# Two-matmul split products in the seven-product FFN up-projection, with accumulating-DMA recombination and a resized activation pool

A Trainium2 kernel in Tile, reviewed for correctness before it was run.

## The reference

~~~python
import math
import jax, jax.numpy as jnp
from jax import lax
import numpy as np
D_MODEL = 2048
BATCH = 1
SEQ = 512
DEPTH = 1
RG_WIDTH = D_MODEL // 2
RG_BLOCKS = 16
RG_BLOCK_DIM = RG_WIDTH // RG_BLOCKS
RG_CONV = 4
RG_C = 8.0
ATTN_HEADS = 8
ATTN_HEAD_DIM = 64
ATTN_V_DIM = 2 * ATTN_HEAD_DIM
ATTN_QK_WIDTH = ATTN_HEADS * 2 * ATTN_HEAD_DIM
ATTN_WIDTH = ATTN_HEADS * ATTN_V_DIM
MIX_WIDTH = RG_WIDTH + ATTN_WIDTH
IN_WIDTH = 2 * RG_WIDTH + 2 * ATTN_QK_WIDTH + ATTN_WIDTH
IN_SPLITS = (RG_WIDTH, 2 * RG_WIDTH, 2 * RG_WIDTH + ATTN_QK_WIDTH, 2 * RG_WIDTH + 2 * ATTN_QK_WIDTH)
D_FF = 5632
FFN_CONV = 3
Q_BLOCK = 128
DEEPNORM_ALPHA = (2.0 * DEPTH) ** 0.25
DEEPNORM_BETA = (8.0 * DEPTH) ** -0.25
LN_EPS = 1e-5
RMS_EPS = 1e-5
kernel_name = "hymba_rglru_diffattn_alibi_convffn_deepnorm"
def _layernorm(x, g, b):
    xf = x.astype(jnp.float32)
    mu = jnp.mean(xf, axis=-1, keepdims=True)
    var = jnp.mean(jnp.square(xf - mu), axis=-1, keepdims=True)
    y = (xf - mu) * lax.rsqrt(var + LN_EPS) * g.astype(jnp.float32) + b.astype(jnp.float32)
    return y.astype(x.dtype)
def _causal_dwconv(x, w, b):
    K = w.shape[0]
    S = x.shape[1]
    xp = jnp.pad(x, ((0, 0), (K - 1, 0), (0, 0)))
    out = xp[:, 0:S] * w[0]
    for k in range(1, K):
        out = out + xp[:, k:k + S] * w[k]
    return out + b
def _lru_combine(left, right):
    a_l, b_l = left
    a_r, b_r = right
    return a_l * a_r, a_r * b_l + b_r
def _rglru_group(rg_x, rg_gate, conv_w, conv_b, wa, ba, wx, bx, lam):
    B, S, _ = rg_x.shape
    u = _causal_dwconv(rg_x, conv_w, conv_b)
    ub = u.reshape(B, S, RG_BLOCKS, RG_BLOCK_DIM)
    r = jax.nn.sigmoid(jnp.einsum('bsgi,gij->bsgj', ub, wa).reshape(B, S, RG_WIDTH) + ba)
    ig = jax.nn.sigmoid(jnp.einsum('bsgi,gij->bsgj', ub, wx).reshape(B, S, RG_WIDTH) + bx)
    log_a = RG_C * r.astype(jnp.float32) * jax.nn.log_sigmoid(lam.astype(jnp.float32))
    a = jnp.exp(log_a)
    mult = jnp.sqrt(-jnp.expm1(2.0 * log_a))
    bterm = mult * (ig * u).astype(jnp.float32)
    _, h = lax.associative_scan(_lru_combine, (a, bterm), axis=1)
    return h.astype(rg_x.dtype) * jax.nn.gelu(rg_gate)
def _diff_attn_group(q, k, v, layer_idx, lq1, lk1, lq2, lk2, subln_g):
    B, S, _ = q.shape
    H, d, V = ATTN_HEADS, ATTN_HEAD_DIM, ATTN_V_DIM
    kh = k.reshape(B, S, H, 2, d)
    vh = v.reshape(B, S, H, V)
    lam_init = 0.8 - 0.6 * math.exp(-0.3 * layer_idx)
    lam = (jnp.exp(jnp.sum(lq1.astype(jnp.float32) * lk1.astype(jnp.float32)))
           - jnp.exp(jnp.sum(lq2.astype(jnp.float32) * lk2.astype(jnp.float32))) + lam_init)
    slopes = jnp.exp2(-8.0 * jnp.arange(1, H + 1, dtype=jnp.float32) / H)
    scale = d ** -0.5
    nb = S // Q_BLOCK
    qb = q.reshape(B, nb, Q_BLOCK, H, 2, d).transpose(1, 0, 2, 3, 4, 5)
    starts = jnp.arange(nb, dtype=jnp.int32) * Q_BLOCK
    kpos = jnp.arange(S, dtype=jnp.int32)
    neg = jnp.finfo(jnp.float32).min
    def block(args):
        q_blk, start = args
        qpos = start + jnp.arange(Q_BLOCK, dtype=jnp.int32)
        dist = qpos[:, None] - kpos[None, :]
        bias = -slopes[:, None, None] * dist.astype(jnp.float32)[None]
        bias = jnp.where((dist >= 0)[None], bias, neg)
        s = jnp.einsum('bqhcd,bkhcd->bhcqk', q_blk, kh,
                       preferred_element_type=jnp.float32) * scale + bias[None, :, None]
        p = jax.nn.softmax(s, axis=-1)
        wgt = p[:, :, 0] - lam * p[:, :, 1]
        return jnp.einsum('bhqk,bkhv->bqhv', wgt.astype(vh.dtype), vh)
    o = lax.map(block, (qb, starts))
    o = o.transpose(1, 0, 2, 3, 4).reshape(B, S, H, V)
    of = o.astype(jnp.float32)
    of = of * lax.rsqrt(jnp.mean(jnp.square(of), axis=-1, keepdims=True) + RMS_EPS)
    of = of * subln_g.astype(jnp.float32) * (1.0 - lam_init)
    return of.astype(q.dtype).reshape(B, S, ATTN_WIDTH)
def setup_inputs(seed: int = 0) -> dict:
    key = jax.random.key(seed)
    ks = jax.random.split(key, 24)
    f32 = jnp.float32
    nrm = lambda k, shape, s: jax.random.normal(k, shape, f32) * s
    a0 = jax.random.uniform(ks[9], (DEPTH, RG_WIDTH), f32, minval=0.9, maxval=0.999)
    return {
        "x": jax.random.normal(ks[0], (BATCH, SEQ, D_MODEL), f32),
        "w_in": nrm(ks[1], (DEPTH, D_MODEL, IN_WIDTH), D_MODEL ** -0.5),
        "rg_conv_w": nrm(ks[2], (DEPTH, RG_CONV, RG_WIDTH), RG_CONV ** -0.5),
        "rg_conv_b": nrm(ks[3], (DEPTH, RG_WIDTH), 0.01),
        "rg_gate_a_w": nrm(ks[4], (DEPTH, RG_BLOCKS, RG_BLOCK_DIM, RG_BLOCK_DIM), RG_BLOCK_DIM ** -0.5),
        "rg_gate_a_b": nrm(ks[5], (DEPTH, RG_WIDTH), 0.01),
        "rg_gate_x_w": nrm(ks[6], (DEPTH, RG_BLOCKS, RG_BLOCK_DIM, RG_BLOCK_DIM), RG_BLOCK_DIM ** -0.5),
        "rg_gate_x_b": nrm(ks[7], (DEPTH, RG_WIDTH), 0.01),
        "rg_lambda": jnp.log(a0) - jnp.log1p(-a0),
        "lam_q1": nrm(ks[10], (DEPTH, ATTN_HEAD_DIM), 0.1),
        "lam_k1": nrm(ks[11], (DEPTH, ATTN_HEAD_DIM), 0.1),
        "lam_q2": nrm(ks[12], (DEPTH, ATTN_HEAD_DIM), 0.1),
        "lam_k2": nrm(ks[13], (DEPTH, ATTN_HEAD_DIM), 0.1),
        "subln_g": 1.0 + nrm(ks[14], (DEPTH, ATTN_V_DIM), 0.02),
        "w_out": nrm(ks[15], (DEPTH, MIX_WIDTH, D_MODEL), MIX_WIDTH ** -0.5 * DEEPNORM_BETA),
        "ln_mix_g": 1.0 + nrm(ks[16], (DEPTH, D_MODEL), 0.02),
        "ln_mix_b": nrm(ks[17], (DEPTH, D_MODEL), 0.02),
        "w_up": nrm(ks[18], (DEPTH, D_MODEL, 2 * D_FF), D_MODEL ** -0.5),
        "ffn_conv_w": nrm(ks[19], (DEPTH, FFN_CONV, 2 * D_FF), FFN_CONV ** -0.5),
        "ffn_conv_b": nrm(ks[20], (DEPTH, 2 * D_FF), 0.01),
        "w_down": nrm(ks[21], (DEPTH, D_FF, D_MODEL), D_FF ** -0.5 * DEEPNORM_BETA),
        "ln_ffn_g": 1.0 + nrm(ks[22], (DEPTH, D_MODEL), 0.02),
        "ln_ffn_b": nrm(ks[23], (DEPTH, D_MODEL), 0.02),
    }
def reference(x, w_in, rg_conv_w, rg_conv_b, rg_gate_a_w, rg_gate_a_b, rg_gate_x_w, rg_gate_x_b,
              rg_lambda, lam_q1, lam_k1, lam_q2, lam_k2, subln_g, w_out, ln_mix_g, ln_mix_b,
              w_up, ffn_conv_w, ffn_conv_b, w_down, ln_ffn_g, ln_ffn_b):
    for i in range(DEPTH):
        proj = jnp.einsum('bsd,de->bse', x, w_in[i])
        rg_x, rg_gate, q, k, v = jnp.split(proj, IN_SPLITS, axis=-1)
        rg_out = _rglru_group(rg_x, rg_gate, rg_conv_w[i], rg_conv_b[i], rg_gate_a_w[i],
                              rg_gate_a_b[i], rg_gate_x_w[i], rg_gate_x_b[i], rg_lambda[i])
        at_out = _diff_attn_group(q, k, v, i, lam_q1[i], lam_k1[i], lam_q2[i], lam_k2[i], subln_g[i])
        mix = jnp.einsum('bsm,md->bsd', jnp.concatenate([rg_out, at_out], axis=-1), w_out[i])
        x = _layernorm(DEEPNORM_ALPHA * x + mix, ln_mix_g[i], ln_mix_b[i])
        hu = _causal_dwconv(jnp.einsum('bsd,df->bsf', x, w_up[i]), ffn_conv_w[i], ffn_conv_b[i])
        g, u = jnp.split(hu, 2, axis=-1)
        ffn = jnp.einsum('bsf,fd->bsd', jax.nn.gelu(g) * u, w_down[i])
        x = _layernorm(DEEPNORM_ALPHA * x + ffn, ln_ffn_g[i], ln_ffn_b[i])
    return x
_drawn_inputs = setup_inputs
def setup_inputs(seed=0):
    import zlib
    import numpy as np
    out = dict(_drawn_inputs(seed))
    spreads = {}
    factors = {'rg_conv_b': 23.838,
     'rg_gate_a_b': 200.0,
     'rg_gate_x_b': 187.259,
     'lam_q1': 8.0,
     'subln_g': 8.0,
     'ln_mix_g': 2.768,
     'ln_mix_b': 2.697,
     'ffn_conv_b': 8.0,
     'ln_ffn_g': 22.619,
     'ln_ffn_b': 23.016,
     'rg_gate_a_w': 3.454}
    for name, (base, spread) in spreads.items():
        noise = np.random.default_rng([zlib.crc32(name.encode()), seed]).standard_normal(out[name].shape)
        drawn = base * np.exp(spread * noise) if base else spread * noise
        out[name] = __import__('jax').numpy.asarray(drawn.astype(out[name].dtype))
    for name, factor in factors.items():
        out[name] = (out[name] * factor).astype(out[name].dtype)
    return out
~~~

## The kernel before

This version passed the check below.

~~~python
import math
from contextlib import ExitStack
import concourse.bass as bass
import concourse.tile as tile
from concourse import mybir
from concourse._compat import with_exitstack
from concourse.bass_utils import run_bass_kernel_spmd as _run
from concourse.masks import make_identity
F32 = mybir.dt.float32
F32R = mybir.dt.float32r
AF = mybir.ActivationFunctionType
ALU = mybir.AluOpType
PSUM = bass.MemoryType.PSUM
P = 128
S = 512
D = 2048
KT = D // P
RG = 1024
RGT = RG // P
H = 8
DH = 64
QB = S // P
DFF = 5632
FT = DFF // P
CHUNKS = [20, 20, 4]
ALPHA = 2.0 ** 0.25
LN_EPS = 1e-5
RMS_EPS = 1e-5
LAM_INIT = 0.8 - 0.6 * math.exp(-0.3 * 0)
NEG = -3.4028234663852886e38
C_CONVW = 0
C_CONVB = C_CONVW + RGT * 4
C_BA = C_CONVB + RGT
C_BX = C_BA + RGT
C_LAM = C_BX + RGT
C_SUB = C_LAM + RGT
C_G1 = C_SUB + 1
C_B1 = C_G1 + KT
C_G2 = C_B1 + KT
C_B2 = C_G2 + KT
C_FW = C_B2 + KT
C_FB = C_FW + 2 * FT * 3
C_LQ = C_FB + 2 * FT
NC_ = C_LQ + 4 * DH
A_BUFS = 62
T_BUFS = 12
RAW_BUFS = 3
RAW_UP = 6
W_BUFS = 3
TK = 0.65
LAG = 5.0
WARM = 7
HALF = S // 2
AHEAD = 5
PLAN = [
    ("v", 0), ("qk", 0), ("x", 0), ("x", 1), ("rec", 0), ("qk", 1), ("g", 0), ("g", 1),
    ("qk", 2), ("x", 2), ("x", 3), ("rec", 1), ("qk", 3), ("g", 2), ("g", 3),
    ("v", 1), ("qk", 4), ("x", 4), ("x", 5), ("rec", 2), ("qk", 5), ("x", 6), ("x", 7),
    ("rec", 3), ("qk", 6), ("qk", 7), ("g", 4), ("g", 5), ("g", 6), ("g", 7),
]
PLAIN = 4
PRODUCTS = ["p1", "p5", "p6", "p2", "p7", "p3", "p4"]
POOL_DT = [2, 5, 8, 11, 14]
DVE_DT = [3, 7, 11, 15]
ORDER = [8, 9, 10, 11, 12, 13, 0, 1, 2, 3, 4, 5, 14, 15, 6, 7]
def f32(ap):
    return ap.bitcast(F32)
@with_exitstack
def trunk_kernel(ctx, tc, xT, w_qkg, w_v, gate_w, w_out0, w_out, w_up0, w_up, w_down, consts, out):
    nc = tc.nc
    const = ctx.enter_context(tc.tile_pool(name="const", bufs=1))
    wp = ctx.enter_context(tc.tile_pool(name="wp", bufs=1))
    act = ctx.enter_context(tc.tile_pool(name="act", bufs=1))
    tmp = ctx.enter_context(tc.tile_pool(name="tmp", bufs=1))
    early = ctx.enter_context(ExitStack())
    rawp = early.enter_context(tc.tile_pool(name="rawp", bufs=1))
    att = early.enter_context(tc.tile_pool(name="att", bufs=1))
    dram = ctx.enter_context(tc.tile_pool(name="dram", bufs=1, space=bass.MemoryType.DRAM))
    psum = ctx.enter_context(tc.tile_pool(name="psum", bufs=1, space=PSUM))
    def bank():
        return psum.tile([P, S], F32, tag="ps", bufs=8, name="ps")
    def a_tile(dt=F32R, name="a"):
        return act.tile([P, S], dt, tag="a", bufs=A_BUFS, name=name)
    def t_tile(dt=F32, name="t"):
        return tmp.tile([P, S], dt, tag="t", bufs=T_BUFS, name=name)
    def small(n, name="sm"):
        return tmp.tile([P, n], F32, tag="sm", bufs=16, name=name, padded_shape=[P, 8])
    def split(src, hi=None, lo=None, mk=a_tile):
        hi = mk(F32R, "hi") if hi is None else hi
        lo = mk(F32R, "lo") if lo is None else lo
        nc.scalar.activation(hi, src, AF.Copy)
        nc.vector.tensor_tensor(lo, src, f32(hi), ALU.subtract)
        return hi, lo
    def mm3(ps, w, x, first, last, onto=False):
        for n, (a, b) in enumerate(((w[0], x[0]), (w[0], x[1]), (w[1], x[0]))):
            nc.tensor.matmul(
                ps, a, b, start=first and n == 0, stop=last and n == 2, skip_group_check=onto
            )
    clock = [0.0]
    side = []
    def spawn(gen, delay):
        side.append([clock[0] + delay, gen])
    def tick(us):
        clock[0] += us
        for task in list(side):
            while task[0] <= clock[0]:
                try:
                    task[0] = clock[0] + next(task[1])
                except StopIteration:
                    side.remove(task)
                    break
    class Weights:
        def __init__(self):
            self.srcs, self.raws, self.parts = [], [], []
            self.pool, self.bufs, self.hold = rawp, RAW_BUFS, False
        def push(self, srcs, keep=False):
            self.srcs.extend((src, keep) for src in srcs)
        def push_tile(self, w, keep=False):
            self.push([w[:, n * 1024 : (n + 1) * 1024] for n in range(2)], keep)
        def raw(self):
            return self.pool.tile([P, 1024], F32, tag="raw", bufs=self.bufs, name="raw")
        def pair(self):
            return [
                wp.tile([P, 1024], F32R, tag=f"w{z}", bufs=W_BUFS, name=f"w{z}") for z in ("hi", "lo")
            ]
        def load(self, upto=RAW_BUFS):
            while self.srcs and len(self.raws) < upto and not self.hold:
                raw = self.raw()
                src, keep = self.srcs.pop(0)
                n = src.shape[-1]
                nc.sync.dma_start(raw[:, :n], src)
                self.raws.append((raw, n, keep))
        def split(self):
            raw, n, keep = self.raws.pop(0)
            halves = []
            if not keep:
                pair = self.pair()
            for i in range(n // 512):
                c = slice(i * 512, (i + 1) * 512)
                to = [None, None] if keep else [z[:, c] for z in pair]
                halves.append(split(raw[:, c], *to))
            self.parts.append(halves)
        def take(self):
            self.load()
            while self.raws and len(self.parts) < 2:
                self.split()
                self.load()
            return self.parts.pop(0)
    W = Weights()
    cst = const.tile([P, NC_], F32, name="cst")
    def col(i, n=1):
        return cst[:, i : i + n]
    ident = const.tile([P, P], F32, name="ident")
    ones = const.tile([P, P], F32, name="ones")
    ones_r = const.tile([P, P], F32R, name="ones_r")
    eps_ln = const.tile([P, 1], F32, name="eps_ln")
    eps_rms = const.tile([P, 1], F32, name="eps_rms")
    ndist = const.tile([P, S + P], F32, name="ndist")
    nlam = const.tile([P, 1], F32, name="nlam")
    subg = const.tile([P, 1], F32, name="subg")
    c8 = const.tile([P, RGT], F32, name="c8")
    nc8 = const.tile([P, RGT], F32, name="nc8")
    def constants():
        make_identity(nc, ident)
        nc.vector.memset(ones, 1.0)
        nc.vector.tensor_copy(ones_r, ones)
        nc.vector.memset(eps_ln, LN_EPS)
        nc.vector.memset(eps_rms, RMS_EPS)
        ndi = t_tile(mybir.dt.int32, "ndi")
        nc.gpsimd.iota(ndi, pattern=[[1, S]], base=-(S - P), channel_multiplier=-1)
        nc.gpsimd.tensor_copy(ndist[:, :S], ndi)
        nc.gpsimd.memset(ndist[:, S:], NEG)
        nc.gpsimd.affine_select(
            out=ndist[:, S - P : S],
            in_=ndist[:, S - P : S],
            compare_op=ALU.is_ge,
            fill=NEG,
            base=0,
            pattern=[[-1, P]],
            channel_multiplier=1,
        )
        lam_p = small(2, "lam_p")
        lprod = t_tile(F32, "lprod")
        for i in range(2):
            o = C_LQ + 2 * i * DH
            nc.vector.tensor_tensor(
                lprod[:, i * DH : (i + 1) * DH], col(o, DH), col(o + DH, DH), ALU.mult
            )
            nc.vector.reduce_sum(
                lam_p[:, i : i + 1], lprod[:, i * DH : (i + 1) * DH], axis=mybir.AxisListType.X
            )
        lam_e = small(2, "lam_e")
        nc.scalar.activation(lam_e, lam_p, AF.Exp)
        nc.vector.tensor_tensor(nlam, lam_e[:, 1:2], lam_e[:, 0:1], ALU.subtract)
        nc.vector.tensor_scalar_add(nlam, nlam, -LAM_INIT)
        nc.vector.tensor_scalar_mul(subg, col(C_SUB), 1.0 - LAM_INIT)
        lam = col(C_LAM, RGT)
        labs = small(RGT, "labs")
        nc.scalar.activation(labs, lam, AF.Abs)
        u = small(RGT, "u")
        nc.scalar.activation(u, labs, AF.Exp, scale=-1.0)
        den = small(RGT, "den")
        nc.vector.tensor_scalar_add(den, u, 2.0)
        nc.vector.reciprocal(den, den)
        s_ = small(RGT, "s")
        nc.vector.tensor_tensor(s_, u, den, ALU.mult)
        s2 = small(RGT, "s2")
        nc.vector.tensor_tensor(s2, s_, s_, ALU.mult)
        poly = small(RGT, "poly")
        nc.vector.memset(poly, 1.0 / 19.0)
        for k in range(17, 0, -2):
            nc.vector.tensor_tensor(poly, poly, s2, ALU.mult)
            nc.vector.tensor_scalar_add(poly, poly, 1.0 / k)
        nc.vector.tensor_tensor(poly, poly, s_, ALU.mult)
        lmin = small(RGT, "lmin")
        nc.vector.tensor_scalar(lmin, lam, 0.0, 8.0, ALU.min, ALU.mult)
        nc.vector.scalar_tensor_tensor(c8, poly, -16.0, lmin, ALU.mult, ALU.add)
        nc.vector.tensor_scalar_mul(nc8, c8, -1.0)
    mix = [None] * KT
    x = [None] * KT
    warm = t_tile(F32R, "warm")
    nc.vector.memset(f32(warm), 0.0)
    wps = bank()
    for _ in range(WARM):
        nc.tensor.matmul(wps, warm[:, :P], warm, start=True, stop=True)
    vt = [None] * QB
    def load_x(kt):
        if kt < KT:
            x[kt] = t_tile(F32, "xraw")
            nc.sync.dma_start(x[kt], xT[kt])
    def v_proj(n):
        pv = [bank() for _ in range(QB)]
        if n == 0:
            load_x(0)
            W.load(1)
            load_x(1)
            W.load(2)
            load_x(2)
            load_x(3)
            W.load(3)
        for unit in range(KT // 2):
            if n == 0:
                x[2 * unit] = split(x[2 * unit])
            parts = W.take()
            if n + unit == 0:
                parts += W.take()
            if n == 0:
                x[2 * unit + 1] = split(x[2 * unit + 1])
                load_x(2 * unit + 4)
                load_x(2 * unit + 5)
            for i in range(2):
                kt = 2 * unit + i
                for tt in range(QB):
                    xs = [z[:, tt * P : (tt + 1) * P] for z in x[kt]]
                    mm3(pv[tt], xs, parts[i], kt == 0, kt == KT - 1)
                tick(4 * TK)
            if n == 0 and unit == 0:
                nc.sync.dma_start(cst, consts)
            if n == 0 and unit == 4:
                constants()
        for tt in range(QB):
            vt[tt] = split(pv[tt])
    def proj():
        ps = bank()
        for half in range(2):
            parts = W.take()
            for kk in range(8):
                kt = half * 8 + kk
                hi, lo = parts[kk // 4]
                c = slice((kk % 4) * P, (kk % 4 + 1) * P)
                mm3(ps, (hi[:, c], lo[:, c]), x[kt], kt == 0, kt == KT - 1)
                if kt < KT - 1:
                    tick(TK)
        return ps
    def attention(h, q, k, v):
        bias = att.tile([P, S + P], F32, tag="bias", bufs=1, name="bias")
        nc.gpsimd.tensor_scalar(
            bias, ndist, float(2.0 ** (-8.0 * (h + 1) / H)), 0.0, ALU.mult, ALU.add
        )
        def scores(qb):
            L = max((qb + 1) * P, 256)
            off = (QB - 1 - qb) * P
            mx = small(2, "mx")
            sc = []
            for c in range(2):
                ps = bank()
                qs = q[c][:, qb * P : (qb + 1) * P]
                nc.tensor.matmul(ps[:, :L], qs, k[c][:, :L], start=True, stop=False)
                nc.tensor.matmul(ps[:, :L], qs, k[2 + c][:, :L], start=False, stop=True)
                s = t_tile(F32, "s")
                nc.vector.tensor_tensor_reduce(
                    s[:, :L], ps[:, :L], bias[:, off : off + L], scale=1.0, scalar=NEG,
                    op0=ALU.add, op1=ALU.max, accum_out=mx[:, c : c + 1],
                )
                sc.append(s)
            nmx = small(2, "nmx")
            nc.vector.tensor_scalar_mul(nmx, mx, -1.0)
            den = small(2, "den")
            for c in range(2):
                nc.scalar.activation(
                    sc[c][:, :L], sc[c][:, :L], AF.Exp, bias=nmx[:, c : c + 1],
                    accum_out=den[:, c : c + 1],
                )
            rec = small(2, "rec")
            nc.vector.reciprocal(rec, den)
            nc.vector.tensor_tensor(rec[:, 1:2], rec[:, 1:2], nlam, ALU.mult)
            L = (qb + 1) * P
            nc.vector.tensor_scalar_mul(sc[0][:, :L], sc[0][:, :L], rec[:, 0:1])
            nc.vector.scalar_tensor_tensor(
                sc[0][:, :L], sc[1][:, :L], rec[:, 1:2], sc[0][:, :L], ALU.mult, ALU.add
            )
            return sc[0]
        def turn(qb, w, wt):
            pt = bank()
            for kb in range(qb + 1):
                nc.tensor.transpose(
                    pt[:, kb * P : (kb + 1) * P], w[:, kb * P : (kb + 1) * P], ident
                )
            src = pt[:, : (qb + 1) * P].rearrange("p (b q) -> p b q", q=P)
            dst = slice((qb % 2) * P, (qb % 2 + 1) * P)
            hi, lo = (z[:, : qb + 1, dst] for z in wt)
            nc.scalar.activation(hi, src, AF.Copy)
            nc.vector.tensor_tensor(lo, src, f32(hi), ALU.subtract)
        def pair(pr):
            n = 2 * (pr + 1)
            return [
                att.tile([P, n, 2 * P], F32R, tag=f"wt{pr}", bufs=2, name="wt") for _ in range(2)
            ]
        def values(po, pr, wt):
            n = 2 * (pr + 1)
            for kb in range(n):
                vs = [z[:, (h % 4) * P : (h % 4 + 1) * P] for z in v[kb]]
                mm3(
                    po[:, pr * 2 * P : (pr + 1) * 2 * P], vs, [z[:, kb, :] for z in wt],
                    kb == 0, kb == n - 1,
                )
        po = None
        prev = scores(0)
        yield LAG
        for pr in range(2):
            wt = pair(pr)
            for z in wt:
                nc.gpsimd.memset(f32(z[:, 2 * pr + 1, :P]), 0.0)
            cur = scores(2 * pr + 1)
            turn(2 * pr, prev, wt)
            yield LAG
            if pr == 0:
                prev = scores(2)
            turn(2 * pr + 1, cur, wt)
            yield LAG
            if pr == 0:
                po = bank()
            values(po, pr, wt)
        sq = t_tile(F32, "sq")
        nc.scalar.activation(sq, po, AF.Square)
        sqs = split(sq, mk=t_tile)
        yield 4.0
        pss = bank()
        for i in range(2):
            nc.tensor.matmul(pss, ones_r, sqs[i], start=i == 0, stop=i == 1)
        rs = t_tile(F32, "rs")
        nc.scalar.activation(rs, pss, AF.Sqrt, scale=1.0 / P, bias=eps_rms)
        nc.vector.reciprocal(rs, rs)
        o = a_tile(F32, "mix")
        nc.vector.scalar_tensor_tensor(o, po, subg, rs, ALU.mult, ALU.mult)
        mix[RGT + h] = o
    def rg_in(j):
        ps = proj()
        uu = t_tile(F32, "uu")
        nc.scalar.activation(
            uu, ps, AF.Identity, scale=col(C_CONVW + 4 * j + 3), bias=col(C_CONVB + j)
        )
        for t in range(1, 4):
            nc.vector.scalar_tensor_tensor(
                uu[:, t:], ps[:, : S - t], col(C_CONVW + 4 * j + 3 - t), uu[:, t:],
                ALU.mult, ALU.add,
            )
        return uu, split(uu, mk=t_tile)
    def recurrence(j0, us, w):
        hi, lo = w
        gates = []
        for i, (uu, s) in enumerate(us):
            for g in range(2):
                c = slice((2 * i + g) * P, (2 * i + g + 1) * P)
                pg = bank()
                mm3(pg, (hi[:, c], lo[:, c]), s, True, True)
                gt = t_tile(F32, "gt")
                nc.scalar.activation(gt, pg, AF.Sigmoid, bias=col((C_BA, C_BX)[g] + j0 + i))
                gates.append(gt)
        ms, as_ = [], []
        for i in range(2):
            j, r = j0 + i, gates[2 * i]
            a = t_tile(F32, "a")
            nc.scalar.activation(a, r, AF.Exp, scale=c8[:, j : j + 1])
            nc.scalar.activation(r, r, AF.Tanh, scale=nc8[:, j : j + 1])
            as_.append(a)
        for i in range(2):
            uu, ig, r, a = us[i][0], gates[2 * i + 1], gates[2 * i], as_[i]
            nc.gpsimd.tensor_tensor(ig, ig, uu, ALU.mult)
            m = t_tile(F32, "m")
            nc.vector.tensor_tensor(m, a, a, ALU.mult)
            nc.vector.scalar_tensor_tensor(m, m, 1.0, r, ALU.add, ALU.mult)
            ms.append(m)
        for m in ms:
            nc.scalar.activation(m, m, AF.Sqrt)
        for i in range(2):
            nc.vector.tensor_tensor(ms[i], ms[i], gates[2 * i + 1], ALU.mult)
            hh = a_tile(F32, "hh")
            nc.vector.tensor_tensor_scan(hh, as_[i], ms[i], 0.0, ALU.mult, ALU.add)
            mix[j0 + i] = hh
        yield 0.0
    def rg_gate(j):
        ps = proj()
        g = t_tile(F32, "gg")
        nc.scalar.activation(g, ps, AF.Gelu_apprx_tanh)
        nc.vector.tensor_tensor(mix[j], mix[j], g, ALU.mult)
    def qk_of(h):
        comp = [slice(0, DH), slice(DH, P)]
        ps = proj()
        q = [a_tile(F32R, "q") for _ in range(2)]
        for c in range(2):
            own, other = comp[c], comp[1 - c]
            nc.scalar.activation(q[c][own], ps[own], AF.Copy, scale=DH**-0.5)
            nc.vector.scalar_tensor_tensor(
                q[c][other], ps[own], DH**-0.5, f32(q[c][own]), ALU.mult, ALU.subtract
            )
        ps = proj()
        k = [a_tile(F32R, "k") for _ in range(4)]
        for c in range(2):
            nc.gpsimd.memset(f32(k[2 + c][comp[1 - c]]), 0.0)
        for c in range(2):
            own, other = comp[c], comp[1 - c]
            split(ps[own], k[c][own], k[2 + c][own])
            nc.scalar.activation(k[c][other], ps[own], AF.Copy)
        spawn(attention(h, q, k, list(vt)), 6.5)
    for kind, i in PLAN:
        if kind == "v":
            if i == 0:
                W.push([w_v[0, 0, :, :512], w_v[0, 0, :, 512:]])
            W.push([w_v[i, u] for u in range(1 - i, KT // 2)])
        elif kind == "rec":
            W.push([gate_w[i]], keep=True)
        else:
            t = {"qk": 2 * i, "x": 2 * H + i, "g": 2 * H + RGT + i}[kind]
            for n in range(2 if kind == "qk" else 1):
                W.push_tile(w_qkg[t + n])
    W.push([w_out0[u] for u in range(KT // 4)])
    for dt in range(KT - 2):
        W.push_tile(w_out[dt], keep=dt == KT - 4)
    W.push([w_up0[u] for u in range(KT // 2)], keep=True)
    for i in range(2, PLAIN):
        for g in range(2):
            W.push_tile(w_up[2 * (i - 2) + g])
    ms = [None] * KT
    def split_mix():
        for i, f in enumerate(ORDER):
            while mix[f] is None:
                yield TK
            ms[i] = split(mix[f])
            yield 2 * TK
    us = {}
    for kind, i in PLAN:
        if kind == "v":
            v_proj(i)
        elif kind == "qk":
            qk_of(i)
        elif kind == "x":
            us[i] = rg_in(i)
        elif kind == "rec":
            spawn(recurrence(2 * i, [us.pop(2 * i), us.pop(2 * i + 1)], W.take()[0]), 4.0)
        else:
            if i == RGT - 2:
                spawn(split_mix(), 0.0)
            rg_gate(i)
        tick(TK)
    class Norm:
        def __init__(self):
            self.zs, self.qs = t_tile(F32, "zs"), t_tile(F32, "qs")
            self.m, self.r = t_tile(F32, "mean"), t_tile(F32, "rstd")
            self.ps = {}
        def shift(self, y):
            pc = bank()
            nc.tensor.matmul(pc, ones, y, start=True, stop=True)
            self.c = t_tile(F32, "shift")
            nc.scalar.activation(self.c, pc, AF.Copy, scale=1.0 / P)
        def add(self, j, y, tok=slice(0, S), eng=nc.gpsimd):
            zs, qs = self.zs[:, tok], self.qs[:, tok]
            if j == 0:
                nc.scalar.activation(qs, y, AF.Square)
                eng.tensor_copy(zs, y)
            else:
                sq = t_tile(F32, "sq")[:, tok]
                nc.scalar.activation(sq, y, AF.Square)
                (nc.vector if j == KT - 2 else eng).tensor_tensor(zs, zs, y, ALU.add)
                eng = nc.vector if j == KT - 2 else nc.gpsimd
                eng.tensor_tensor(qs, qs, sq, ALU.add)
        def sums(self, z, q, tok, first):
            if first:
                self.ps[tok.start] = bank()
            for i, t in enumerate((z, q)):
                nc.tensor.matmul(
                    self.ps[tok.start][:, i * HALF : (i + 1) * HALF], ones, t,
                    start=first and i == 0, stop=not first and i == 1,
                )
        def presum(self, tok):
            self.sums(self.zs[:, tok], self.qs[:, tok], tok, True)
        def last(self, y, tok):
            sq = t_tile(F32, "sq")[:, tok]
            nc.scalar.activation(sq, y, AF.Square)
            self.sums(y, sq, tok, False)
            ps = self.ps.pop(tok.start)
            m, r = self.m[:, tok], self.r[:, tok]
            nc.scalar.activation(r, ps[:, :HALF], AF.Square, scale=1.0 / D)
            nc.vector.tensor_scalar_mul(m, ps[:, :HALF], 1.0 / D)
            nc.vector.scalar_tensor_tensor(r, ps[:, HALF:], 1.0 / D, r, ALU.mult, ALU.subtract)
            nc.scalar.activation(r, r, AF.Sqrt, bias=eps_ln)
            nc.vector.reciprocal(r, r)
        def apply(self, y, tok, sub=nc.vector, mul=nc.vector):
            sub.tensor_tensor(y, y, self.m[:, tok], ALU.subtract)
            mul.tensor_tensor(y, y, self.r[:, tok], ALU.mult)
    halves = [slice(0, HALF), slice(HALF, S)]
    norm = Norm()
    ys, xrs, wl = [], [], []
    def residual(dt, ps):
        y = a_tile(F32, "y")
        nc.vector.scalar_tensor_tensor(y, xrs.pop(0), ALPHA, ps, ALU.mult, ALU.add)
        if dt == 0:
            norm.shift(y)
        nc.vector.tensor_tensor(y, y, norm.c, ALU.subtract)
        ys.append(y)
        norm.add(dt, y)
    for dt in range(KT):
        if dt == 3:
            W.hold = True
        if W.hold and not W.raws:
            assert not side
            early.close()
            W.pool = ctx.enter_context(tc.tile_pool(name="rawu", bufs=1))
            W.bufs, W.hold = RAW_UP, False
            W.load()
        xr = t_tile(F32, "xr")
        nc.sync.dma_start(xr, xT[dt])
        xrs.append(xr)
        if dt == 0:
            continue
        if dt == 1:
            pair = [bank(), bank()]
            for u in range(KT // 4):
                parts = W.take()
                for kk in range(4):
                    i = 4 * u + kk
                    tick(2 * TK)
                    assert ms[i] is not None
                    hi, lo = parts[kk // 2]
                    for o in range(2):
                        c = slice((kk % 2 * 2 + o) * P, (kk % 2 * 2 + o + 1) * P)
                        mm3(pair[o], (hi[:, c], lo[:, c]), ms[i], i == 0, i == KT - 1)
            for o in range(2):
                residual(o, pair[o])
            continue
        if dt >= KT - 2:
            wl.append([W.take(), W.take()])
            ys.append(a_tile(F32, "y"))
            continue
        ps = bank()
        for n in range(2):
            parts = W.take()
            for kk in range(8):
                i = n * 8 + kk
                hi, lo = parts[kk // 4]
                c = slice((kk % 4) * P, (kk % 4 + 1) * P)
                mm3(ps, (hi[:, c], lo[:, c]), ms[i], i == 0, i == KT - 1)
        residual(dt, ps)
    for tok in halves:
        for dt in range(KT - 2, KT):
            ps = bank()
            for i in range(KT):
                hi, lo = wl[dt - KT + 2][i // 8][i % 8 // 4]
                c = slice((i % 4) * P, (i % 4 + 1) * P)
                mm3(ps[:, tok], (hi[:, c], lo[:, c]), [z[:, tok] for z in ms[i]], i == 0, i == KT - 1)
                if dt == KT - 1 and i == 11:
                    norm.presum(tok)
            y = ys[dt][:, tok]
            nc.vector.scalar_tensor_tensor(
                y, xrs[dt - KT + 2][:, tok], ALPHA, ps[:, tok], ALU.mult, ALU.add
            )
            nc.vector.tensor_tensor(y, y, norm.c[:, tok], ALU.subtract)
            if dt < KT - 1:
                norm.add(dt, y, tok)
            else:
                norm.last(y, tok)
    x1 = [[None, None] for _ in range(KT)]
    x1d = dram.tile([KT, P, S], F32, name="x1d")
    hidd = dram.tile([FT, P, S], F32, name="hidd")
    ks = [k for j in range(KT // 2) for k in (j, j + KT // 2)]
    pu = [bank() for _ in range(4)]
    wu = [None] * KT
    def sides(z):
        return z[:, :HALF], z[:, HALF:]
    def up_first(n, tok):
        kt, h = ks[n], int(tok.start > 0)
        if wu[n] is None:
            wu[n : n + 2] = W.take()
        x1[kt][h] = a_tile(F32R, "x1")
        y = ys[kt][:, tok]
        norm.apply(y, tok, nc.gpsimd if h and n > 1 else nc.vector)
        nc.scalar.activation(y, y, AF.Identity, scale=col(C_G1 + kt), bias=col(C_B1 + kt))
        xs = split(y, *sides(x1[kt][h]))
        hi, lo = wu[n]
        for t in range(4):
            c = slice(t * P, (t + 1) * P)
            mm3(pu[t][:, tok], (hi[:, c], lo[:, c]), xs, n + h == 0, n == KT - 1 and h == 1)
        if h and n % 2:
            for k in (ks[n - 1], kt):
                nc.sync.dma_start(x1d[k], ys[k])
    for n in range(KT + AHEAD):
        if n < KT:
            up_first(n, halves[0])
        if n >= AHEAD:
            up_first(n - AHEAD, halves[1])
    form = {}
    def forms(j):
        a, b = ys[j], ys[j + KT // 2]
        sub = nc.gpsimd.tensor_tensor
        t14, t23 = t_tile(F32, "t14"), t_tile(F32, "t23")
        (t1, t4), (t2, t3) = sides(t14), sides(t23)
        (b11, b12), (b21, b22) = sides(a), sides(b)
        sub(t1, b12, b11, ALU.subtract)
        sub(t2, t1, b22, ALU.subtract)
        sub(t4, t2, b21, ALU.add)
        sub(t3, b22, b12, ALU.subtract)
        h14, l14 = a_tile(F32R, "hi"), a_tile(F32R, "lo")
        nc.scalar.activation(h14, t14, AF.Copy, scale=-1.0)
        nc.vector.scalar_tensor_tensor(l14, t14, -1.0, f32(h14), ALU.mult, ALU.subtract)
        h23, l23 = split(t23)
        form["p1", j], form["p2", j] = sides(x1[j][0]), sides(x1[j + KT // 2][0])
        form["p3", j] = sides(x1[j + KT // 2][1])
        form["p5", j], form["p4", j] = zip(sides(h14), sides(l14))
        form["p6", j], form["p7", j] = zip(sides(h23), sides(l23))
    def conv(t, src, ti, *ds):
        for d in ds:
            nc.vector.scalar_tensor_tensor(
                t[:, d:], src[:, : S - d], col(C_FW + 3 * ti + 2 - d), t[:, d:], ALU.mult, ALU.add
            )
    def tap(src, ti):
        t = t_tile(F32, "cv")
        nc.scalar.activation(t, src, AF.Identity, scale=col(C_FW + 3 * ti + 2), bias=col(C_FB + ti))
        return t
    def activate(i, pss):
        g, u = [tap(ps, 2 * i + n) for n, ps in enumerate(pss)]
        conv(g, pss[0], 2 * i, 1, 2)
        conv(u, pss[1], 2 * i + 1, 1, 2)
        nc.scalar.activation(g, g, AF.Gelu_apprx_tanh)
        nc.vector.tensor_tensor(g, g, u, ALU.mult)
        nc.sync.dma_start(hidd[i], g)
    class Pair:
        def __init__(self, i):
            self.i, self.raw, self.w = i, {}, {}
        def load(self, *names):
            for name in names:
                g, n = {"r21": (1, 0), "r22": (1, 1), "r11": (0, 0), "r12": (0, 1)}[name]
                raw = self.raw[name] = W.raw()
                nc.sync.dma_start(raw, w_up[2 * (self.i - 2) + g][:, n * 1024 : (n + 1) * 1024])
        def onto(self, name, src):
            g, n = src
            nc.gpsimd.dma_start(
                self.raw[name], w_up[2 * (self.i - 2) + g][:, n * 1024 : (n + 1) * 1024],
                accum_op=ALU.add,
            )
        def split(self, name, raw):
            self.w[name] = split(self.raw[raw], *W.pair())
        def before(self, at):
            add = nc.vector.tensor_tensor
            if at == -6:
                self.load("r21")
                self.onto("r21", (1, 1))
            elif at == -4:
                self.load("r11", "r12")
            elif at == -2:
                self.split("p1", "r11")
                s2 = self.raw["s2"] = W.raw()
                add(s2, self.raw["r21"], self.raw["r11"], ALU.add)
                self.onto("r11", (1, 0))
            elif at == -1:
                self.split("p5", "r21")
            elif at == 0:
                self.load("r22")
                self.split("p6", "s2")
            elif at == 1:
                self.split("p2", "r12")
            elif at == 2:
                add(self.raw["s2"], self.raw["s2"], self.raw["r12"], ALU.add)
                self.split("p7", "r11")
            elif at == 3:
                self.split("p3", "s2")
            elif at == 4:
                self.split("p4", "r22")
        def product(self, at):
            if at == 0:
                self.x, self.y, self.z = [bank()[:, :HALF] for _ in range(3)]
            name = PRODUCTS[at]
            ps = {"p5": self.y, "p3": self.y, "p2": self.z}.get(name, self.x)
            new = name in ("p1", "p5", "p2")
            hi, lo = self.w.pop(name)
            n = KT // 2
            for j in range(n):
                c = slice(j * P, (j + 1) * P)
                mm3(ps, (hi[:, c], lo[:, c]), form[name, j], new and j == 0, j == n - 1, not new)
        def early(self, at):
            copy, add = nc.scalar.activation, nc.vector.tensor_tensor
            a, b = slice(0, HALF), slice(HALF, S)
            if at == 1:
                self.cg = a_tile(F32, "cg")
                copy(self.cg[:, a], self.x, AF.Copy)
            elif at == 2:
                self.p5 = t_tile(F32, "p5")[:, :HALF]
                copy(self.p5, self.y, AF.Copy)
            elif at == 3:
                copy(self.cg[:, b], self.x, AF.Copy)
            elif at == 4:
                add(self.cg[:, a], self.cg[:, a], self.z, ALU.add)
            elif at == 5:
                self.cu = a_tile(F32, "cu")
                copy(self.cu[:, b], self.x, AF.Copy, scale=-1.0)
            elif at == 6:
                add(self.cg[:, b], self.cg[:, b], self.y, ALU.add)
                add(self.cu[:, b], self.cu[:, b], self.p5, ALU.subtract)
            elif at == 7:
                copy(self.cu[:, a], self.x, AF.Copy, scale=-1.0)
        def late(self, at):
            if at == 6:
                self.g = tap(self.cg, 2 * self.i)
                conv(self.g, self.cg, 2 * self.i, 1)
            elif at == 7:
                conv(self.g, self.cg, 2 * self.i, 2)
                self.u = tap(self.cu, 2 * self.i + 1)
            elif at == 8:
                conv(self.u, self.cu, 2 * self.i + 1, 1)
            elif at == 9:
                nc.scalar.activation(self.g, self.g, AF.Gelu_apprx_tanh)
            elif at == 10:
                conv(self.u, self.cu, 2 * self.i + 1, 2)
            elif at == 11:
                nc.vector.tensor_tensor(self.g, self.g, self.u, ALU.mult)
            elif at == 12:
                nc.sync.dma_start(hidd[self.i], self.g)
    pairs = [Pair(i) for i in range(PLAIN, FT)]
    NP = len(PRODUCTS)
    def step(k, what, *reach):
        for n, pair in enumerate(pairs):
            if k - NP * n in range(*reach):
                getattr(pair, what)(k - NP * n)
    activate(0, pu[:2])
    activate(1, pu[2:])
    j = 0
    for i in range(2, PLAIN):
        pss = []
        for g in range(2):
            ps = bank()
            for half in range(2):
                parts = W.take()
                left = 4 * (PLAIN - i) - 2 * g - half
                if left <= 6:
                    step(-left, "before", -6, 5)
                for kk in range(8):
                    kt = half * 8 + kk
                    hi, lo = parts[kk // 4]
                    c = slice((kk % 4) * P, (kk % 4 + 1) * P)
                    for h, tok in enumerate(halves):
                        mm3(
                            ps[:, tok], (hi[:, c], lo[:, c]), sides(x1[kt][h]),
                            kt + h == 0, kt == KT - 1 and h == 1,
                        )
                forms(j)
                j += 1
            pss.append(ps)
        activate(i, pss)
    W.push([w_down[n] for n in range(sum(CHUNKS[:-1]) * 2)])
    W.push([w_down[n] for n in range(sum(CHUNKS[:-1]) * 2, FT * 2)], keep=True)
    hid = {}
    def ready(upto):
        for i in range(len(hid), min(upto, FT)):
            t = t_tile(F32, "hid")
            nc.sync.dma_start(t, hidd[i])
            hid[i] = split(t)
    last = NP * len(pairs)
    for k in range(last):
        step(k, "early", 1, 8)
        step(k, "before", -6, 5)
        step(k, "late", 6, 13)
        step(k, "product", 0, NP)
        ready({last - 5: 4, last - 3: 12, last - 2: 16}.get(k, 0))
        if k == last - 4:
            W.load()
    for k in range(last, last + 6):
        step(k, "early", 1, 8)
        step(k, "late", 6, 13)
    def down_blocks():
        while True:
            for hi, lo in W.take():
                for n in range(4):
                    c = slice(n * P, (n + 1) * P)
                    yield hi[:, c], lo[:, c]
    acc, wd = [], down_blocks()
    norm2 = Norm()
    at = 0
    for c, n in enumerate(CHUNKS[:-1]):
        ready(at + n)
        for dt in range(KT):
            if c == 0:
                acc.append(a_tile(F32, "acc"))
                nc.sync.dma_start(acc[dt], x1d[dt])
            ps = bank()
            for kk in range(n):
                mm3(ps, next(wd), hid[at + kk], kk == 0, kk == n - 1)
                if dt == KT - 1 and kk:
                    ready(at + n + kk)
            nc.vector.scalar_tensor_tensor(
                acc[dt], acc[dt], 1.0 if c else ALPHA, ps, ALU.mult, ALU.add
            )
            if c == len(CHUNKS) - 2:
                if dt == 3:
                    norm2.shift(acc[0])
                for d in range(4) if dt == 3 else [dt] if dt > 3 else []:
                    nc.gpsimd.tensor_tensor(acc[d], acc[d], norm2.c, ALU.subtract)
        at += n
    CH = CHUNKS[-1]
    ready(FT)
    hs = [hid[FT - CH + k] for k in range(CH)]
    def finish(tok, dp):
        o = t_tile(F32, "o")
        for i in range(2):
            dt = 2 * dp + i
            y = acc[dt][:, tok]
            norm2.apply(y, tok, *[nc.gpsimd if dt in POOL_DT else nc.vector] * 2)
            oi, g, b = o[:, i * HALF : (i + 1) * HALF], col(C_G2 + dt), col(C_B2 + dt)
            if dt in DVE_DT:
                nc.vector.tensor_scalar(oi, y, g, b, ALU.mult, ALU.add)
            else:
                nc.scalar.activation(oi, y, AF.Identity, scale=g, bias=b)
        nc.sync.dma_start(out[:, 2 * dp : 2 * dp + 2, tok], o.rearrange("p (i t) -> p i t", i=2))
    wd = []
    for tok in halves:
        for dt in range(KT):
            if len(wd) <= dt:
                wd.extend(W.take())
            hi, lo = wd[dt]
            ps = bank()[:, tok]
            for kk in range(CH):
                cc = slice(kk * P, (kk + 1) * P)
                mm3(ps, (hi[:, cc], lo[:, cc]), [z[:, tok] for z in hs[kk]], kk == 0, kk == CH - 1)
            if dt == KT - 1:
                norm2.presum(tok)
            y = acc[dt][:, tok]
            nc.vector.tensor_tensor(y, y, ps, ALU.add)
            if dt < KT - 1:
                norm2.add(dt, y, tok, nc.vector)
            else:
                norm2.last(y, tok)
            if tok.start and dt % 2:
                finish(halves[0], dt // 2)
    for dp in range(KT // 2):
        finish(halves[1], dp)
_INS = ["xT", "w_qkg", "w_v", "gate_w", "w_out0", "w_out", "w_up0", "w_up", "w_down", "consts"]
def _layout(inputs):
    import numpy as np
    g = {k: np.asarray(v) for k, v in inputs.items()}
    f = np.float32
    def tiles(w, cols):
        k = w.shape[0] // P
        w = w.reshape(k, P, -1, P)
        return np.ascontiguousarray(w.transpose(2, 1, 0, 3)[cols]).reshape(len(cols), P, k * P)
    a = {}
    a["xT"] = np.ascontiguousarray(g["x"][0].T).reshape(KT, P, S)
    w = g["w_in"][0]
    rgx, rgg = list(range(0, 8)), list(range(8, 16))
    qk = [t for h in range(H) for t in (16 + h, 24 + h)]
    a["w_qkg"] = tiles(w, qk + rgx + rgg)
    wv = w[:, 4096:].reshape(KT // 2, 2, P, 2, 512)
    a["w_v"] = np.ascontiguousarray(wv.transpose(3, 0, 2, 1, 4)).reshape(2, KT // 2, P, 1024)
    gw = np.zeros((RGT // 2, P, 2, 2, P), f)
    for i, n in enumerate(("rg_gate_a_w", "rg_gate_x_w")):
        b = g[n][0].reshape(RGT // 2, 2, 2, 64, 64)
        gw[:, :64, :, i, :64] = b[:, :, 0].transpose(0, 2, 1, 3)
        gw[:, 64:, :, i, 64:] = b[:, :, 1].transpose(0, 2, 1, 3)
    a["gate_w"] = gw.reshape(RGT // 2, P, 4 * P)
    wo = g["w_out"][0].reshape(KT, P, D)[ORDER].reshape(D, D)
    a["w_out"] = tiles(wo, list(range(2, KT)))
    w = wo.reshape(KT // 4, 4, P, KT, P)[:, :, :, :2]
    a["w_out0"] = np.ascontiguousarray(w.transpose(0, 2, 1, 3, 4)).reshape(KT // 4, P, 1024)
    up = [t for i in range(FT) for t in (i, FT + i)]
    a["w_up"] = tiles(g["w_up"][0], up[4:])
    w = g["w_up"][0].reshape(2, KT // 2, P, 2 * FT, P)[:, :, :, up[:4]]
    a["w_up0"] = np.ascontiguousarray(w.transpose(1, 2, 0, 3, 4)).reshape(KT // 2, P, 1024)
    wd = g["w_down"][0].reshape(FT, P, KT, P)
    parts, at = [], 0
    for n in CHUNKS:
        w = wd[at : at + n].transpose(1, 2, 0, 3).reshape(P, -1, 1024)
        parts.append(w.transpose(1, 0, 2))
        at += n
    a["w_down"] = np.ascontiguousarray(np.concatenate(parts))
    c = np.zeros((P, NC_), f)
    def put(at, v):
        c[:, at : at + v.shape[1]] = v
    put(C_CONVW, g["rg_conv_w"][0].reshape(4, RGT, P).transpose(2, 1, 0).reshape(P, -1))
    for at, n in ((C_CONVB, "rg_conv_b"), (C_BA, "rg_gate_a_b"), (C_BX, "rg_gate_x_b"),
                  (C_LAM, "rg_lambda"), (C_SUB, "subln_g"), (C_G1, "ln_mix_g"),
                  (C_B1, "ln_mix_b"), (C_G2, "ln_ffn_g"), (C_B2, "ln_ffn_b")):
        put(at, g[n][0].reshape(-1, P).T)
    fw = g["ffn_conv_w"][0].reshape(3, 2 * FT, P)[:, up]
    put(C_FW, fw.transpose(2, 1, 0).reshape(P, -1))
    put(C_FB, g["ffn_conv_b"][0].reshape(2 * FT, P)[up].T)
    for i, n in enumerate(("lam_q1", "lam_k1", "lam_q2", "lam_k2")):
        put(C_LQ + i * DH, np.broadcast_to(g[n][0], (P, DH)))
    a["consts"] = c
    return a
def build(arrays):
    import concourse.bacc as bacc
    nc = bacc.Bacc("TRN2", target_bir_lowering=False, num_devices=1)
    args = [
        nc.dram_tensor(f"in_{n}", arrays[n].shape, F32, kind="ExternalInput").ap() for n in _INS
    ]
    args.append(nc.dram_tensor("out", (P, KT, S), F32, kind="ExternalOutput").ap())
    with tile.TileContext(nc) as tc:
        trunk_kernel(tc, *args)
    return nc
def kernel(**inputs):
    import numpy as np
    arrays = _layout(inputs)
    nc = build(arrays)
    r = _run(nc, [{f"in_{n}": arrays[n] for n in _INS}], core_ids=[0])
    got = r.results[0]["out"]
    return np.ascontiguousarray(got.transpose(1, 0, 2).reshape(D, S).T)[None]
~~~

## The change

The seven-product up-projection spends three half-bank matmuls per weight block on split fp32r precision. The new `mm2` streams the high and low halves of the activation side by side in one 512-wide matmul, and adds the low-weight term with one 256-wide matmul. The two column halves of each PSUM bank are then carried through the recombination and folded together by an accumulating DMA. The recombination tiles move to a three-slot "c" tag beside the raw weights, and the "a" pool shrinks to 58 slots so that everything still fits in SBUF.

~~~diff
--- before.py
+++ after.py
@@ -41,9 +41,9 @@
 C_FW = C_B2 + KT
 C_FB = C_FW + 2 * FT * 3
 C_LQ = C_FB + 2 * FT
 NC_ = C_LQ + 4 * DH
-A_BUFS = 62
+A_BUFS = 58
 T_BUFS = 12
 RAW_BUFS = 3
 RAW_UP = 6
 W_BUFS = 3
@@ -94,8 +94,15 @@
     def mm3(ps, w, x, first, last, onto=False):
         for n, (a, b) in enumerate(((w[0], x[0]), (w[0], x[1]), (w[1], x[0]))):
             nc.tensor.matmul(
                 ps, a, b, start=first and n == 0, stop=last and n == 2, skip_group_check=onto
+            )
+    def mm2(ps, w, x, first, last, onto=False):
+        n = ps.shape[-1] // 2
+        steps = [(ps, w[0], x), (ps[:, :n], w[1], x[:, :n])]
+        for k, (o, a, b) in enumerate(reversed(steps) if last else steps):
+            nc.tensor.matmul(
+                o, a, b, start=first and k == 0, stop=last and k == 1, skip_group_check=onto
             )
     clock = [0.0]
     side = []
     def spawn(gen, delay):
@@ -628,16 +635,18 @@
         sub(t1, b12, b11, ALU.subtract)
         sub(t2, t1, b22, ALU.subtract)
         sub(t4, t2, b21, ALU.add)
         sub(t3, b22, b12, ALU.subtract)
-        h14, l14 = a_tile(F32R, "hi"), a_tile(F32R, "lo")
-        nc.scalar.activation(h14, t14, AF.Copy, scale=-1.0)
-        nc.vector.scalar_tensor_tensor(l14, t14, -1.0, f32(h14), ALU.mult, ALU.subtract)
-        h23, l23 = split(t23)
-        form["p1", j], form["p2", j] = sides(x1[j][0]), sides(x1[j + KT // 2][0])
-        form["p3", j] = sides(x1[j + KT // 2][1])
-        form["p5", j], form["p4", j] = zip(sides(h14), sides(l14))
-        form["p6", j], form["p7", j] = zip(sides(h23), sides(l23))
+        form["p1", j], form["p2", j] = x1[j][0], x1[j + KT // 2][0]
+        form["p3", j] = x1[j + KT // 2][1]
+        for name, t in (("p5", t1), ("p4", t4)):
+            z = form[name, j] = a_tile(F32R, "hl")
+            hi, lo = sides(z)
+            nc.scalar.activation(hi, t, AF.Copy, scale=-1.0)
+            nc.vector.scalar_tensor_tensor(lo, t, -1.0, f32(hi), ALU.mult, ALU.subtract)
+        for name, t in (("p6", t2), ("p7", t3)):
+            form[name, j] = a_tile(F32R, "hl")
+            split(t, *sides(form[name, j]))
     def conv(t, src, ti, *ds):
         for d in ds:
             nc.vector.scalar_tensor_tensor(
                 t[:, d:], src[:, : S - d], col(C_FW + 3 * ti + 2 - d), t[:, d:], ALU.mult, ALU.add
@@ -696,54 +705,60 @@
             elif at == 4:
                 self.split("p4", "r22")
         def product(self, at):
             if at == 0:
-                self.x, self.y, self.z = [bank()[:, :HALF] for _ in range(3)]
+                self.x, self.y, self.z = bank(), bank(), bank()
             name = PRODUCTS[at]
             ps = {"p5": self.y, "p3": self.y, "p2": self.z}.get(name, self.x)
             new = name in ("p1", "p5", "p2")
             hi, lo = self.w.pop(name)
             n = KT // 2
             for j in range(n):
                 c = slice(j * P, (j + 1) * P)
-                mm3(ps, (hi[:, c], lo[:, c]), form[name, j], new and j == 0, j == n - 1, not new)
+                mm2(ps, (hi[:, c], lo[:, c]), form[name, j], new and j == 0, j == n - 1, not new)
         def early(self, at):
+            two = lambda z: z.rearrange("p (z t) -> p z t", z=2)
             copy, add = nc.scalar.activation, nc.vector.tensor_tensor
             a, b = slice(0, HALF), slice(HALF, S)
+            x, y, z = [two(k) for k in (self.x, self.y, self.z)]
             if at == 1:
-                self.cg = a_tile(F32, "cg")
-                copy(self.cg[:, a], self.x, AF.Copy)
+                self.cg = W.pool.tile([P, 2 * S], F32, tag="c", bufs=3, name="cg")
+                self.g2 = two(self.cg)
+                copy(self.g2[:, :, a], x, AF.Copy)
             elif at == 2:
-                self.p5 = t_tile(F32, "p5")[:, :HALF]
-                copy(self.p5, self.y, AF.Copy)
+                self.p5 = two(t_tile(F32, "p5"))
+                copy(self.p5, y, AF.Copy)
             elif at == 3:
-                copy(self.cg[:, b], self.x, AF.Copy)
+                copy(self.g2[:, :, b], x, AF.Copy)
             elif at == 4:
-                add(self.cg[:, a], self.cg[:, a], self.z, ALU.add)
+                add(self.g2[:, :, a], self.g2[:, :, a], z, ALU.add)
             elif at == 5:
-                self.cu = a_tile(F32, "cu")
-                copy(self.cu[:, b], self.x, AF.Copy, scale=-1.0)
+                self.cu = W.pool.tile([P, 2 * S], F32, tag="c", bufs=3, name="cu")
+                self.u2 = two(self.cu)
+                copy(self.u2[:, :, b], x, AF.Copy, scale=-1.0)
             elif at == 6:
-                add(self.cg[:, b], self.cg[:, b], self.y, ALU.add)
-                add(self.cu[:, b], self.cu[:, b], self.p5, ALU.subtract)
+                add(self.g2[:, :, b], self.g2[:, :, b], y, ALU.add)
+                nc.gpsimd.dma_start(self.cg[:, :S], self.cg[:, S:], accum_op=ALU.add)
+                add(self.u2[:, :, b], self.u2[:, :, b], self.p5, ALU.subtract)
             elif at == 7:
-                copy(self.cu[:, a], self.x, AF.Copy, scale=-1.0)
+                copy(self.u2[:, :, a], x, AF.Copy, scale=-1.0)
+                nc.gpsimd.dma_start(self.cu[:, :S], self.cu[:, S:], accum_op=ALU.add)
         def late(self, at):
-            if at == 6:
-                self.g = tap(self.cg, 2 * self.i)
+            if at == 8:
+                self.g = tap(self.cg[:, :S], 2 * self.i)
+            elif at == 9:
                 conv(self.g, self.cg, 2 * self.i, 1)
-            elif at == 7:
+            elif at == 10:
                 conv(self.g, self.cg, 2 * self.i, 2)
-                self.u = tap(self.cu, 2 * self.i + 1)
-            elif at == 8:
+                self.u = tap(self.cu[:, :S], 2 * self.i + 1)
+            elif at == 11:
                 conv(self.u, self.cu, 2 * self.i + 1, 1)
-            elif at == 9:
                 nc.scalar.activation(self.g, self.g, AF.Gelu_apprx_tanh)
-            elif at == 10:
+            elif at == 13:
                 conv(self.u, self.cu, 2 * self.i + 1, 2)
-            elif at == 11:
+            elif at == 14:
                 nc.vector.tensor_tensor(self.g, self.g, self.u, ALU.mult)
-            elif at == 12:
+            elif at == 15:
                 nc.sync.dma_start(hidd[self.i], self.g)
     pairs = [Pair(i) for i in range(PLAIN, FT)]
     NP = len(PRODUCTS)
     def step(k, what, *reach):
@@ -786,16 +801,16 @@
     last = NP * len(pairs)
     for k in range(last):
         step(k, "early", 1, 8)
         step(k, "before", -6, 5)
-        step(k, "late", 6, 13)
+        step(k, "late", 8, 16)
         step(k, "product", 0, NP)
         ready({last - 5: 4, last - 3: 12, last - 2: 16}.get(k, 0))
         if k == last - 4:
             W.load()
-    for k in range(last, last + 6):
+    for k in range(last, last + 9):
         step(k, "early", 1, 8)
-        step(k, "late", 6, 13)
+        step(k, "late", 8, 16)
     def down_blocks():
         while True:
             for hi, lo in W.take():
                 for n in range(4):
~~~

## The check

The check is the build for the chip, then a run in the instruction-level simulator with its race detector on. The run must end, and the outputs must be finite and agree with the reference within bounds. The ways it can end:

A. it passes
B. a data race: two accesses to the same memory (SBUF, PSUM or DRAM) that nothing orders, a PSUM bank conflict among them
C. a semaphore race: a wait that different increments can meet, or an increment or clear that is not ordered with a wait and can change what the wait sees
D. deadlock or hang: instructions wait on each other for ever, whether the build finds the cycle, the simulator stops, or the run times out
E. NaN or inf turns up in an output or on the way
F. wrong values: finite, but they differ from the reference by more than the check allows
G. a read of memory that was never written or still holds another tile's data, or an access out of bounds
H. the build refuses the kernel: no space, an operand or instruction that the hardware rules do not allow, or a check of the builder such as low-precision accumulation
I. the chip stops the program with an error

## The review, before the run

**Arithmetic of `mm2`.** Each form is now one `[hi | lo]` tile. The full matmul writes w_hi·x_hi and w_hi·x_lo into the two halves of the bank. The narrow one adds w_lo·x_hi to the first half. The sum of the halves equals the old `mm3`. Safe.

**PSUM flags.** On a first block the full-width matmul carries `start`. By the PSUM page that clears the whole bank's bits, and the narrow matmul then adds. With `last` the order is reversed, so the full matmul carries `stop`. `first` and `last` never coincide, since n is 8. Three banks per pair, as before.

**Recombination.** `two` gives [P,2,256] on a bank and [P,2,512] on `cg`. Slices `a` and `b` select matching halves. `conv` and `tap` read only the first S columns, after the accumulate DMA, which Tile orders. Tag "c" has at most three live tiles: at step 8 `cg` and `cu` of one pair and `cg` of the next. `late` ends at 15, and `range(last, last + 9)` reaches it for the last pair. Safe.

**SBUF space.** Per partition: constants about 7.3 KB, `wp` 24576 B, "a" 58·2048 = 118784 B, `tmp` 25088 B, `rawu` 9·4096 = 36864 B. The total is about 212,580 B. The SBUF page leaves 224 − 16 = about 208 KiB. It fits by a few hundred bytes.

**Slots of tag "a": least trusted.** The cut from 62 to 58 applies to the whole kernel, while the saving (`cg`, `cu` leaving the tag) is only in the FFN. Live tiles in earlier phases:

- End of `qk_of(6)`: `x` 16·2 = 32, second `vt` 8, `hh` 8, attention outputs of heads 0–5 6. That is 54. `q` adds 2 and `k` adds 4, giving 60.
- With 58 slots, the two `q` tiles and the two memset tiles `k[2]`, `k[3]` fill the pool. The first write of `k[0]` has no slot.
- `x` is released only by the projection of `("g", 7)`, and `vt` by head 7. `hh` and the attention outputs are released by `split_mix`, whose own "a" tiles come later in order. The `q` and `k` tiles of head 6 are released by that head's scores, which need `k[0]`.
- Reordering cannot rescue it. `spawn(attention(...), 6.5)` emits `scores(0)` inside the first projection of `qk_of(7)`. Its "ps" tiles are therefore first written before those of the second projection and of g4–g7. They wait for `k[0]`, so no later bank can be opened and `x` is never released. That closes the cycle.
- With 62 slots, 60 fitted. Head 7's `q` made 62, and its `k` could wait for head 6's last scores.

A second place shows the same shortage. At the end of the out-projection: `ms` 32, `ys[0..13]` 14, kept weights `wl[0]` 8, and the first `w_up0` unit, which `take()` splits ahead, 4. That is 58. `ys[14]` then needs a 59th. `wl[0]` is freed only by the second token half's matmuls. Their bank follows the `presum` bank in first-write order, and `presum` needs `ys[14]`.

**Other phases at 58.** `up_first` peaks at 55. `forms(5)` wants 60, but the following matmuls release `x1[0..7][1]` independently. The steady FFN holds 24 + 32 = 56. The down-projection reaches 40 + 16 = 56. These pass, which may be why 58 looked sufficient.

**Races, NaN, unwritten reads.** Both halves of each bank are written before `early` reads them, and every column of `cg` and `cu` is written before its DMA. Nothing found.

Chances: A 9%, B 1%, C 1%, D 80%, E 1%, F 2%, G 1%, H 4%, I 1%.

Forecast: D.

## The result

The version deadlocked.

~~~text
DeadlockException: Deadlock detected!
Tile wt_4207 (needed by I-4209, InstMemset from kernel.py::350) is waiting for a slot of tag 'wt0' of pool 'att' (bufs=2); all of that tag's slots are held by wt_3942, wt_3943.
Tile bias_4141 (needed by I-4142, InstTensorScalarPtr from kernel.py::284) is waiting for a slot of tag 'bias' (without tag= or offset=, a tile's tag is its name) of pool 'att' (bufs=1); all of that tag's slots are held by bias_3877.
Tile wt_4367 (needed by I-4369, InstMemset from kernel.py::350) is waiting for a slot of tag 'wt1' of pool 'att' (bufs=2); all of that tag's slots are held by wt_4081, wt_4082.
Tile k_3818 (needed by I-3824, InstActivation from kernel.py::91) is waiting for a slot of tag 'a' of pool 'act' (bufs=58); all of that tag's slots are held by hh_1038, hh_1041, hh_1968, hh_1971, hh_3174, hh_3177, hh_3671, hh_3674, hi_117, hi_141, hi_174, hi_186, hi_218, hi_230, hi_262, hi_2672, hi_2676, hi_2680, hi_2684, hi_274, hi_306, hi_318, hi_412, hi_424, hi_456, hi_468, hi_496, hi_508, k_3820, k_3821, lo_118, lo_142, lo_175, lo_187, lo_219, lo_231, lo_263, lo_2673, lo_2677, lo_2681, lo_2685, lo_275, lo_307, lo_319, lo_413, lo_425, lo_457, lo_469, lo_497, lo_509, mix_1151, mix_1595, mix_ [cut]
Tile whi_4057 (needed by I-4059, InstActivation from kernel.py::91) is waiting for a slot of tag 'whi' (without tag= or offset=, a tile's tag is its name) of pool 'wp' (bufs=3); all of that tag's slots are held by whi_3863, whi_3925, whi_3986.
Tile raw_4063 (needed by I-4064, InstDMACopy from kernel.py::138) is waiting for a slot of tag 'raw' (without tag= or offset=, a tile's tag is its name) of pool 'rawp' (bufs=3); all of that tag's slots are held by raw_3869, raw_3931, raw_3992.
If the tiles on a line above must be live at the same time, raise bufs= for their tag or give some of them another tag.
  line 945, in kernel: nc = build(arrays)
  line 939, in build: with tile.TileContext(nc) as tc:
~~~

## The repair

A later version passed the same check. Against the failing version:

~~~diff
--- before.py
+++ after.py
@@ -42,10 +42,10 @@
 C_FB = C_FW + 2 * FT * 3
 C_LQ = C_FB + 2 * FT
 NC_ = C_LQ + 4 * DH
-A_BUFS = 58
+A_BUFS = 60
 T_BUFS = 12
 RAW_BUFS = 3
-RAW_UP = 6
+RAW_UP = 5
 W_BUFS = 3
 TK = 0.65
 LAG = 5.0
~~~

## Why

The fault is `A_BUFS = 58`. Tag "a" serves the whole kernel, and the tiles that the change moved out of it, `cg` and `cu`, live only in the FFN.

**Which trip.** The waiter is k_3818, needed by I-3824. In `qk_of`, four `k` tiles (3818–3821) are followed by two memsets (3822, 3823), so I-3824 is the first write of `k[0]`, in `split(ps[own], k[c][own], k[2 + c][own])`. The memsets have already given slots to `k[2]` and `k[3]`, the listed k_3820 and k_3821. All eight `hh` tiles are held, so this is after the last recurrence. Two `bias` tiles, 3877 and 4141, are numbered above it, one per head, so it is head 6.

**The slots.** The visible list shows 8 `hh`, 20 `hi`, 20 `lo` and 2 `k`, which makes 50. The `hi` and `lo` tiles are 32 for `x` and 8 for the second `vt`. The list is cut after the first `mix` names. By the code the other eight are the attention outputs of heads 0–5 and head 6's two `q` tiles. Together that is 58.

**Why none comes free.** Every holder is first written before `k[0]` in code order, and every last reader comes after it.
- `q`, `k[2]` and `k[3]` wait for head 6's scores, which need `k[0]`.
- `vt` waits for head 7.
- `hh` and the attention outputs wait for later gates and for `split_mix`, whose own tiles come later in tag "a".
- `x` waits for the projections of `qk_of(7)` and g4–g7.

Those projections do not read `k[0]`. However, `scores(0)` of head 6 is emitted inside the first projection of `qk_of(7)`, so its "ps" banks come before all later ones in first-write order.

The weight lines agree. `tick` reaches head 6's delay of 6.5 two matmul groups into the second half of that first projection. The numbers match: whi_3863 and its partner, four split instructions, raw_3869 with its DMA, six matmuls, then bias_3877. `take()` splits one part ahead, so whi_3863 belongs to the second projection and is still held: that projection never finished. The waits on `wt0`, `wt1`, `bias`, `whi` and `raw` follow from this one; head 7's `bias` and `wt` stand behind head 6's.

**The repair.** `A_BUFS = 60` removes the fault. The 58 held tiles plus `k[0]` and `k[1]` make exactly 60, so `scores(0)` can run. Head 7's `q` and `k` need six slots and can take the six that head 6 gives back after its last scores. This is a cure, since the memory is now really there, but with no slot spare at that point. By the count 59 would still fail, since `scores(0)` also needs `k[1]` (not run).

`RAW_UP = 5` plays no part in the cycle. It appears to pay for the room: two "a" slots cost 4096 bytes per partition and one raw buffer gives back 4096, where the review counted only a few hundred bytes free. `A_BUFS = 60` with `RAW_UP = 6` was not run.

The rest of the change (`mm2`, `forms`, the accumulating DMA, the "c" tag) is untouched by the repair, and the later version passed with it.

**Not settled.** The tool prints no bank wait, so the part that first-write order plays is read from the code. The build reports one stuck state, so the shortage that the review found at `ys[14]` never showed. By its count 60 covers that too: 58 live tiles plus `ys[14]` and `ys[15]`.

## On a chip

It does no harm on a chip in this form, because the exception comes while the kernel is being built (`line 939, in build: with tile.TileContext(nc) as tc:`) and no program results. The checker is not being over-strict, since, in the order in which the code first writes its banks, the tiles must be live together. This rests on the tool message and the code.

## The review in hindsight

The review was right, and the build stopped at the tile it named. The deciding step was to treat the cut from 62 to 58 as a change to every phase: "The cut from 62 to 58 applies to the whole kernel, while the saving (`cg`, `cu` leaving the tag) is only in the FFN." It then counted 54 tiles before head 6's `q` and `k`, noticed that the memsets give `k[2]` and `k[3]` slots before `k[0]`, and said that "The first write of `k[0]` has no slot."

It also closed the escape through reordering, by placing the banks of `scores(0)` before those of the later projections in first-write order.

Its second shortage, at `ys[14]`, was neither confirmed nor refuted, because the build stopped at the earlier state. No real flaw shows in the steps that led to the forecast.

## What to carry to other kernels

When the bufs of a shared tag is lowered, recount the live tiles at the peak of every phase that uses the tag, not only in the phase whose tiles were moved out. Count in first-write order: a memset can take slots for later members of a group while the first member goes without. Then ask whether each holder's last reader can run without the waiter, including through banks that must be opened in code order.
